# MoE round tail: joint PSUM tensor, merged last-expert adds, later position of those adds, and earlier token-row copies

A Trainium2 kernel in raw Bass, reviewed for correctness before it was run.

## The reference

~~~python
import math
import jax, jax.numpy as jnp
from jax import lax
import numpy as np
D_MODEL = 1024
BATCH = 1
SEQ = 256
DEPTH = 2
DEC_BATCH = 8
DEC_SEQ = 4
PAST_LEN = 1024
PAGE_SIZE = 128
HG_HEADS = 4
HG_DIM = 128
HG_WIDTH = HG_HEADS * HG_DIM
SSM_HEADS = 8
SSM_HEAD_DIM = 64
SSM_WIDTH = SSM_HEADS * SSM_HEAD_DIM
SSM_GROUPS = 2
SSM_STATE = 128
SSM_CONV = 4
SSM_CONV_DIM = SSM_WIDTH + 2 * SSM_GROUPS * SSM_STATE
ATT_WINDOWS = (128, 512, 2048)
ATT_DILATIONS = (1, 4, 16)
ATT_N_GROUPS = 3
ATT_HEADS = 4
ATT_HEAD_DIM = 64
ATT_WIDTH = ATT_HEADS * ATT_HEAD_DIM
ATT_KEYS = 128
ATT_BLOCK = 128
ATT_SCALE = ATT_HEAD_DIM ** -0.5
SCAN_CHUNK = 64
OFF_HG = 0
OFF_SSM = OFF_HG + 4 * HG_WIDTH
OFF_ATT = OFF_SSM + SSM_WIDTH + SSM_CONV_DIM + SSM_HEADS
OFF_GATE = OFF_ATT + ATT_N_GROUPS * 3 * ATT_WIDTH
N_IN = OFF_GATE + 3 * D_MODEL
D_FF = 11 * D_MODEL // 4
N_EXPERTS = 8
TOP_K = 2
D_FF_EXPERT = 7 * D_MODEL // 2
N_DENSE = (DEPTH + 1) // 2
N_MOE = DEPTH // 2
EPS = 1e-6
kernel_name = 'hybrid_hgrn2_ssd_dilated_decoder_step'
def rms_norm(x, gain):
    xf = x.astype(jnp.float32)
    y = xf * lax.rsqrt(jnp.mean(xf * xf, axis=-1, keepdims=True) + EPS)
    return (y * gain.astype(jnp.float32)).astype(x.dtype)
def _pad_time(a, pad):
    return jnp.pad(a, [(0, 0), (0, pad)] + [(0, 0)] * (a.ndim - 2))
def _to_chunks(a, c):
    b, l = a.shape[:2]
    return jnp.moveaxis(a.reshape((b, l // c, c) + a.shape[2:]), 1, 0)
def _from_chunks(a):
    n, b, c = a.shape[:3]
    return jnp.moveaxis(a, 0, 1).reshape((b, n * c) + a.shape[3:])
def hgrn2_recurrence(q, k, logf, v, s0):
    L = q.shape[1]
    c = min(SCAN_CHUNK, L)
    pad = (-L) % c
    qs, ks, fs, vs = [_to_chunks(_pad_time(a.astype(jnp.float32), pad), c) for a in (q, k, logf, v)]
    causal = jnp.tril(jnp.ones((c, c), dtype=bool))
    def step(S, inp):
        qc, kc, fc, vc = inp
        G = jnp.cumsum(fc, axis=1)
        rel = jnp.where(causal[None, :, :, None, None], G[:, :, None] - G[:, None, :], -jnp.inf)
        attn = jnp.einsum('bthd,bshd,btshd->bhts', qc, kc, jnp.exp(rel))
        o = (jnp.einsum('bhts,bshv->bthv', attn, vc)
             + jnp.einsum('bthd,bhdv->bthv', qc * jnp.exp(G), S))
        g_last = G[:, -1]
        k_dec = kc * jnp.exp(g_last[:, None] - G)
        S = jnp.exp(g_last)[..., None] * S + jnp.einsum('bshd,bshv->bhdv', k_dec, vc)
        return S, o
    S, o = lax.scan(step, s0.astype(jnp.float32), (qs, ks, fs, vs))
    return _from_chunks(o)[:, :L], S
def ssd_recurrence(x, dt, a, bm, cm, h0):
    b, L, H, P = x.shape
    G, N = bm.shape[2], bm.shape[3]
    R = H // G
    c = min(SCAN_CHUNK, L)
    pad = (-L) % c
    x = x.reshape(b, L, G, R, P)
    dt = dt.reshape(b, L, G, R)
    xs, dts, bs, cs = [_to_chunks(_pad_time(t.astype(jnp.float32), pad), c) for t in (x, dt, bm, cm)]
    la = a.astype(jnp.float32).reshape(G, R)
    causal = jnp.tril(jnp.ones((c, c), dtype=bool))
    def step(h, inp):
        xc, dtc, bc, cc = inp
        cum = jnp.cumsum(dtc * la, axis=1)
        rel = jnp.where(causal[None, :, :, None, None], cum[:, :, None] - cum[:, None, :], -jnp.inf)
        cb = jnp.einsum('btgn,bsgn->btsg', cc, bc)
        w = cb[..., None] * jnp.exp(rel) * dtc[:, None]
        y = jnp.einsum('btsgr,bsgrp->btgrp', w, xc)
        y = y + jnp.einsum('btgn,bgrpn->btgrp', cc, h) * jnp.exp(cum)[..., None]
        c_last = cum[:, -1]
        w_in = jnp.exp(c_last[:, None] - cum) * dtc
        h = jnp.exp(c_last)[..., None, None] * h + jnp.einsum('bsgrp,bsgn,bsgr->bgrpn', xc, bc, w_in)
        return h, y
    h, y = lax.scan(step, h0.astype(jnp.float32).reshape(b, G, R, P, N), (xs, dts, bs, cs))
    y = _from_chunks(y)[:, :L].reshape(b, L, H, P)
    return y, h.reshape(b, H, P, N)
def causal_dwconv(prefix, u, w, bias):
    L = u.shape[1]
    full = jnp.concatenate([prefix.astype(u.dtype), u], axis=1)
    y = bias
    for j in range(SSM_CONV):
        y = y + full[:, j:j + L] * w[j]
    return y, full[:, -(SSM_CONV - 1):]
def dilated_attention_prompt(q, k, v, dil):
    b, L, H, D = q.shape
    M = L // dil
    P = min(ATT_BLOCK, M)
    Mp = -(-M // P) * P
    nb = Mp // P
    def classes(a):
        return jnp.pad(a.reshape(b, M, dil, H, D), ((0, 0), (0, Mp - M), (0, 0), (0, 0), (0, 0)))
    def band(a):
        ap = jnp.pad(a, ((0, 0), (P, 0), (0, 0), (0, 0), (0, 0)))
        prev = ap[:, :Mp].reshape(b, nb, P, dil, H, D)
        cur = ap[:, P:].reshape(b, nb, P, dil, H, D)
        return jnp.concatenate([prev, cur], axis=2)
    qb = classes(q).reshape(b, nb, P, dil, H, D)
    kb = band(classes(k))
    vb = band(classes(v)).astype(jnp.float32)
    s = jnp.einsum('bnqrhd,bnkrhd->bnrhqk', qb, kb, preferred_element_type=jnp.float32) * ATT_SCALE
    iq = jnp.arange(P)[:, None]
    ik = jnp.arange(2 * P)[None, :]
    dist = P + iq - ik
    blk = jnp.arange(nb)[:, None, None]
    valid = (dist >= 0) & (dist <= ATT_KEYS) & (blk * P - P + ik >= 0)
    s = jnp.where(valid[None, :, None, None], s, -jnp.inf)
    m = jnp.max(s, axis=-1, keepdims=True)
    p = jnp.exp(s - m)
    den = jnp.sum(p, axis=-1, keepdims=True)
    o = jnp.einsum('bnrhqk,bnkrhd->bnqrhd', p, vb) / jnp.transpose(den, (0, 1, 4, 2, 3, 5))
    lse = jnp.transpose((m + jnp.log(den))[..., 0], (0, 1, 4, 2, 3))
    o = o.reshape(b, Mp, dil, H, D)[:, :M].reshape(b, L, H, D)
    lse = lse.reshape(b, Mp, dil, H)[:, :M].reshape(b, L, H)
    return o, lse
def dilated_attention_sample(q, k, v, buf, dil):
    wb, S = buf.shape[1], q.shape[1]
    keys = jnp.concatenate([buf[:, :, 0].astype(k.dtype), k], axis=1)
    vals = jnp.concatenate([buf[:, :, 1].astype(v.dtype), v], axis=1)
    idx = wb + jnp.arange(S)[:, None] - dil * jnp.arange(ATT_KEYS + 1)[None, :]
    valid = idx >= 0
    idx = jnp.maximum(idx, 0)
    kg = keys[:, idx]
    vg = vals[:, idx].astype(jnp.float32)
    s = jnp.einsum('bshd,bsjhd->bshj', q, kg, preferred_element_type=jnp.float32) * ATT_SCALE
    s = jnp.where(valid[None, :, None, :], s, -jnp.inf)
    m = jnp.max(s, axis=-1, keepdims=True)
    p = jnp.exp(s - m)
    den = jnp.sum(p, axis=-1, keepdims=True)
    o = jnp.einsum('bshj,bsjhd->bshd', p, vg) / den
    return o, (m + jnp.log(den))[..., 0]
def token_mixers(h, lb, w_in, hg_norm, conv_w, conv_b, dt_bias, a_log, d_skip, ssm_norm,
                 q_norm, k_norm, w_out_hg, w_out_ssm, w_out_att, w_o,
                 hg_s0, ssm_h0, conv_prefix, kv_bufs):
    b, L, _ = h.shape
    proj = h @ w_in
    hq, hf, hi, hg = jnp.split(proj[..., OFF_HG:OFF_SSM], 4, axis=-1)
    heads = lambda t: t.reshape(b, L, HG_HEADS, HG_DIM)
    fgate = lb + (1.0 - lb) * jax.nn.sigmoid(hf.astype(jnp.float32))
    o_hg, s_hg = hgrn2_recurrence(heads(jax.nn.silu(hq)), heads(1.0 - fgate),
                                  heads(jnp.log(fgate)), heads(hi), hg_s0)
    y_hg = (rms_norm(o_hg, hg_norm) * jax.nn.silu(heads(hg).astype(jnp.float32)))
    y_hg = y_hg.reshape(b, L, HG_WIDTH).astype(h.dtype)
    ssm = proj[..., OFF_SSM:OFF_ATT]
    z = ssm[..., :SSM_WIDTH]
    xbc = ssm[..., SSM_WIDTH:SSM_WIDTH + SSM_CONV_DIM]
    dt_raw = ssm[..., SSM_WIDTH + SSM_CONV_DIM:]
    xbc_c, conv_state = causal_dwconv(conv_prefix, xbc, conv_w, conv_b)
    xbc_c = jax.nn.silu(xbc_c)
    gn = SSM_GROUPS * SSM_STATE
    xs = xbc_c[..., :SSM_WIDTH].reshape(b, L, SSM_HEADS, SSM_HEAD_DIM)
    bm = xbc_c[..., SSM_WIDTH:SSM_WIDTH + gn].reshape(b, L, SSM_GROUPS, SSM_STATE)
    cm = xbc_c[..., SSM_WIDTH + gn:].reshape(b, L, SSM_GROUPS, SSM_STATE)
    dt = jax.nn.softplus(dt_raw.astype(jnp.float32) + dt_bias.astype(jnp.float32))
    a = -jnp.exp(a_log.astype(jnp.float32))
    y, s_ssm = ssd_recurrence(xs, dt, a, bm, cm, ssm_h0)
    y = y + d_skip.astype(jnp.float32)[:, None] * xs.astype(jnp.float32)
    y_ssm = rms_norm(y.reshape(b, L, SSM_WIDTH) * jax.nn.silu(z.astype(jnp.float32)), ssm_norm)
    y_ssm = y_ssm.astype(h.dtype)
    att = proj[..., OFF_ATT:OFF_GATE].reshape(b, L, ATT_N_GROUPS, 3, ATT_HEADS, ATT_HEAD_DIM)
    outs, lses, new_kv = [], [], []
    for g in range(ATT_N_GROUPS):
        qg = rms_norm(att[:, :, g, 0], q_norm[g])
        kg = rms_norm(att[:, :, g, 1], k_norm[g])
        vg = att[:, :, g, 2]
        if kv_bufs is None:
            o, lse = dilated_attention_prompt(qg, kg, vg, ATT_DILATIONS[g])
            keep = min(ATT_WINDOWS[g], L)
            new_kv.append(jnp.stack([kg, vg], axis=2)[:, L - keep:])
        else:
            o, lse = dilated_attention_sample(qg, kg, vg, kv_bufs[g], ATT_DILATIONS[g])
            new_kv.append(jnp.stack([kg, vg], axis=2))
        outs.append(o)
        lses.append(lse)
    wts = jax.nn.softmax(jnp.stack(lses), axis=0)
    y_att = jnp.sum(wts[..., None] * jnp.stack(outs), axis=0)
    y_att = y_att.reshape(b, L, ATT_WIDTH).astype(h.dtype)
    gates = jax.nn.sigmoid(proj[..., OFF_GATE:].astype(jnp.float32)).reshape(b, L, 3, D_MODEL)
    mixed = (gates[:, :, 0] * (y_hg @ w_out_hg)
             + gates[:, :, 1] * (y_ssm @ w_out_ssm)
             + gates[:, :, 2] * (y_att @ w_out_att))
    out = mixed.astype(h.dtype) @ w_o
    return out, (s_hg, s_ssm, conv_state, new_kv[0], new_kv[1], new_kv[2])
def swiglu(h, w_up, w_down):
    g, u = jnp.split(h @ w_up, 2, axis=-1)
    return (jax.nn.silu(g) * u) @ w_down
def moe_swiglu(h, w_router, w_up, w_down):
    logits = jnp.einsum('bld,de->ble', h, w_router, preferred_element_type=jnp.float32)
    top_v, top_i = lax.top_k(logits, TOP_K)
    top_w = jax.nn.softmax(top_v, axis=-1)
    combine = jnp.sum(top_w[..., None] * jax.nn.one_hot(top_i, N_EXPERTS, dtype=jnp.float32), axis=-2)
    out = jnp.zeros(h.shape, jnp.float32)
    for e in range(N_EXPERTS):
        out = out + combine[..., e:e + 1] * swiglu(h, w_up[e], w_down[e])
    return out.astype(h.dtype)
def setup_inputs(seed: int = 0) -> dict:
    key = jax.random.key(seed)
    ks = iter(jax.random.split(key, 40))
    f32 = jnp.float32
    nrm = lambda shape, scale: scale * jax.random.normal(next(ks), shape, f32)
    gain = lambda shape: 1.0 + 0.02 * jax.random.normal(next(ks), shape, f32)
    kv_shape = lambda w: (DEPTH, DEC_BATCH, min(w, PAST_LEN), 2, ATT_HEADS, ATT_HEAD_DIM)
    dt0 = jnp.exp(jax.random.uniform(next(ks), (DEPTH, SSM_HEADS), f32, math.log(1e-3), math.log(0.1)))
    dt_bias = dt0 + jnp.log(-jnp.expm1(-dt0))
    a_log = jnp.log(jax.random.uniform(next(ks), (DEPTH, SSM_HEADS), f32, 1.0, 16.0))
    return {
        'x_prompt': nrm((BATCH, SEQ, D_MODEL), 1.0),
        'x_sample': nrm((DEC_BATCH, DEC_SEQ, D_MODEL), 1.0),
        'state_hgrn': nrm((DEPTH, DEC_BATCH, HG_HEADS, HG_DIM, HG_DIM), 0.5),
        'state_ssm': nrm((DEPTH, DEC_BATCH, SSM_HEADS, SSM_HEAD_DIM, SSM_STATE), 0.3),
        'state_conv': nrm((DEPTH, DEC_BATCH, SSM_CONV - 1, SSM_CONV_DIM), 1.0),
        'cache_kv_w128': nrm(kv_shape(ATT_WINDOWS[0]), 1.0),
        'cache_kv_w512': nrm(kv_shape(ATT_WINDOWS[1]), 1.0),
        'cache_kv_w2048': nrm(kv_shape(ATT_WINDOWS[2]), 1.0),
        'w_in': nrm((DEPTH, D_MODEL, N_IN), D_MODEL ** -0.5),
        'mix_norm': gain((DEPTH, D_MODEL)),
        'hgrn_lb_logits': nrm((DEPTH, HG_WIDTH), 1.0),
        'hgrn_norm': gain((DEPTH, HG_DIM)),
        'ssm_conv_w': nrm((DEPTH, SSM_CONV, SSM_CONV_DIM), SSM_CONV ** -0.5),
        'ssm_conv_b': nrm((DEPTH, SSM_CONV_DIM), 0.02),
        'ssm_dt_bias': dt_bias,
        'ssm_a_log': a_log,
        'ssm_d': gain((DEPTH, SSM_HEADS)),
        'ssm_norm': gain((DEPTH, SSM_WIDTH)),
        'att_q_norm': gain((DEPTH, ATT_N_GROUPS, ATT_HEAD_DIM)),
        'att_k_norm': gain((DEPTH, ATT_N_GROUPS, ATT_HEAD_DIM)),
        'w_out_hgrn': nrm((DEPTH, HG_WIDTH, D_MODEL), HG_WIDTH ** -0.5),
        'w_out_ssm': nrm((DEPTH, SSM_WIDTH, D_MODEL), SSM_WIDTH ** -0.5),
        'w_out_att': nrm((DEPTH, ATT_WIDTH, D_MODEL), ATT_WIDTH ** -0.5),
        'w_o': nrm((DEPTH, D_MODEL, D_MODEL), D_MODEL ** -0.5),
        'ffn_norm': gain((DEPTH, D_MODEL)),
        'w_ffn_up': nrm((N_DENSE, D_MODEL, 2 * D_FF), D_MODEL ** -0.5),
        'w_ffn_down': nrm((N_DENSE, D_FF, D_MODEL), D_FF ** -0.5),
        'w_router': nrm((N_MOE, D_MODEL, N_EXPERTS), D_MODEL ** -0.5),
        'w_moe_up': nrm((N_MOE, N_EXPERTS, D_MODEL, 2 * D_FF_EXPERT), D_MODEL ** -0.5),
        'w_moe_down': nrm((N_MOE, N_EXPERTS, D_FF_EXPERT, D_MODEL), D_FF_EXPERT ** -0.5),
    }
def reference(x_prompt, x_sample, state_hgrn, state_ssm, state_conv, cache_kv_w128, cache_kv_w512,
              cache_kv_w2048, w_in, mix_norm, hgrn_lb_logits, hgrn_norm, ssm_conv_w, ssm_conv_b,
              ssm_dt_bias, ssm_a_log, ssm_d, ssm_norm, att_q_norm, att_k_norm, w_out_hgrn, w_out_ssm,
              w_out_att, w_o, ffn_norm, w_ffn_up, w_ffn_down, w_router, w_moe_up, w_moe_down):
    lb_soft = jax.nn.softmax(hgrn_lb_logits.astype(jnp.float32), axis=0)
    lb_table = jnp.cumsum(lb_soft, axis=0) - lb_soft[0]
    def run(x, layer_state):
        new_states = []
        for l in range(DEPTH):
            hg_s0, ssm_h0, conv_prefix, kv_bufs = layer_state(l, x.shape[0], x.dtype)
            h = rms_norm(x, mix_norm[l])
            mix_out, st = token_mixers(h, lb_table[l], w_in[l], hgrn_norm[l], ssm_conv_w[l], ssm_conv_b[l],
                                       ssm_dt_bias[l], ssm_a_log[l], ssm_d[l], ssm_norm[l],
                                       att_q_norm[l], att_k_norm[l], w_out_hgrn[l], w_out_ssm[l],
                                       w_out_att[l], w_o[l], hg_s0, ssm_h0, conv_prefix, kv_bufs)
            x = x + mix_out
            h = rms_norm(x, ffn_norm[l])
            if l % 2 == 0:
                x = x + swiglu(h, w_ffn_up[l // 2], w_ffn_down[l // 2])
            else:
                x = x + moe_swiglu(h, w_router[l // 2], w_moe_up[l // 2], w_moe_down[l // 2])
            new_states.append(st)
        return x, [jnp.stack(f) for f in zip(*new_states)]
    def fresh_state(l, b, dtype):
        return (jnp.zeros((b, HG_HEADS, HG_DIM, HG_DIM), jnp.float32),
                jnp.zeros((b, SSM_HEADS, SSM_HEAD_DIM, SSM_STATE), jnp.float32),
                jnp.zeros((b, SSM_CONV - 1, SSM_CONV_DIM), dtype),
                None)
    def cached_state(l, b, dtype):
        return (state_hgrn[l], state_ssm[l], state_conv[l],
                (cache_kv_w128[l], cache_kv_w512[l], cache_kv_w2048[l]))
    y_prompt, (p_hgrn, p_ssm, p_conv, p_kv128, p_kv512, p_kv2048) = run(x_prompt, fresh_state)
    y_sample, (s_hgrn, s_ssm, s_conv, s_kv128, s_kv512, s_kv2048) = run(x_sample, cached_state)
    return (y_prompt, y_sample, p_hgrn, p_ssm, p_conv, p_kv128, p_kv512, p_kv2048,
            s_hgrn, s_ssm, s_conv, s_kv128, s_kv512, s_kv2048)
_drawn_inputs = setup_inputs
def setup_inputs(seed=0):
    import zlib
    import numpy as np
    out = dict(_drawn_inputs(seed))
    spreads = {}
    factors = {'hgrn_norm': 2.814, 'ssm_d': 2.881, 'att_q_norm': 7.192, 'att_k_norm': 3.927}
    for name, (base, spread) in spreads.items():
        noise = np.random.default_rng([zlib.crc32(name.encode()), seed]).standard_normal(out[name].shape)
        drawn = base * np.exp(spread * noise) if base else spread * noise
        out[name] = __import__('jax').numpy.asarray(drawn.astype(out[name].dtype))
    for name, factor in factors.items():
        out[name] = (out[name] * factor).astype(out[name].dtype)
    return out
~~~

## The kernel before

This version passed the check below.

Parts that the change does not touch are left out, as marked.

~~~python
from contextlib import ExitStack
import concourse.bass as bass
from concourse import mybir
F32 = mybir.dt.float32
I32 = mybir.dt.int32
U32 = mybir.dt.uint32
ALU = mybir.AluOpType
ACT = mybir.ActivationFunctionType
AX = mybir.AxisListType
P = 128
D = 1024
KT = D // P
TP, DB, DS = 256, 8, 4
TS = DB * DS
T = TP + TS
DEPTH = 2
HH, SH, AH = 4, 8, 4
AG = 3
CONV = 4
TAIL = CONV - 1
NEXP = 8
FF = 11 * D // 4
FE = 7 * D // 2
NDT = FF // P
EPS = 1e-6
NEG = -1e30
LN_MIN = 1e-19
SCALE = 64 ** -0.5
OFF_SSM = 4 * HH * P
OFF_DT = OFF_SSM + 512 + 1024
OFF_ATT = OFF_DT + SH
N_IN = OFF_ATT + AG * 3 * 256 + 3 * D
BLK = [(0, 128), (128, 128), (256, 32)]
LEVELS = [1, 2, 4, 8, 16, 32, 64, 128]
PADW = TAIL + TP
PADT = PADW + DB * (TAIL + DS)
CW = PADT - TAIL
SLAB = 2048
RING = 4
ESLAB = 4608
MRING = 7
CAP = 96
OFF_END = 8192.0
TT = CAP // 32
FA, FB = 512, 384
V_MIX, V_FFN, V_CW, V_CB, V_SN, V_HN, V_LB, V_QN, V_KN, V_N = 0, 8, 16, 48, 56, 60, 61, 65, 68, 71
NS_HG, NS_SSM, NS_AG, NS_OUT, NS_WO = 8, 6, 21, 5, 4
N_PROJ = 2 * (NS_HG + NS_SSM + NS_AG)
AT_VTOK, AT_LEVEL, AT_SAME, AT_DT, AT_KD, AT_CTAIL, AT_HG_ST, AT_TOKC = 14, 19, 20, 27, 35, 36, 37, 39
AT_HEAD, AT_QK, AT_HG_MEAN = (38, 40, 43, 45), (42, 49, 62), 47
AT_XTOK, AT_BTOK, AT_EVENT, AT_SSM_ST, AT_STATE, AT_SSM_MEAN, AT_KV = 50, 51, 52, 54, (55, 58, 61, 64), 67, 69
QK_BANKS = ((4, 0, 2, 1), (0, 1, 2, 4), (0, 1, 2, 3))
GATE0 = 46
NKEY = 128 + 4 * 128 + 4 * 64 + AG * TS
NS_MIX = NS_HG + NS_SSM + NS_AG + NS_OUT + NS_WO
NS_DUP, NS_DDN = NDT, 2 * KT
NS_DENSE = NS_DUP + NS_DDN
SIG_MAX = 2.0 ** 62
PER = dict(
# ... lines 60 to 71 left out
FFN_PER = dict(f_gained=8, f_squared=8, f_summed=1, f_rstd=1, f_ready=8)
def hybrid_decoder(nc, x_prompt, x_sample, state_hgrn, state_ssm, state_conv, cache_kv_w128, cache_kv_w512,
# ... lines 74 to 77 left out
                   s_hgrn, s_ssm, s_conv, s_kv128, s_kv512, s_kv2048):
    ctx = ExitStack()
    with ctx:
        def sb(name, shape, dt=F32):
            return ctx.enter_context(nc.sbuf_tensor(name, shape, dt))
        def sem(name):
            return ctx.enter_context(nc.semaphore(name))
# ... lines 85 to 113 left out
        G = view(arena, A0, 4, T)
# ... lines 115 to 176 left out
        first_pick = view(arena, 5376, TT, CAP)
        xrow = [xT[:, :, :].rearrange("p k t -> p (k t)")[:, D * b:D * b + D] for b in range(2)]
        xrow.append(view(arena, 5888, D))
        ylo = [eslot[0][:, 0:D], eslot[0][:, D:2 * D], eslot[1][:, 0:D]]
        yhi = [eslot[0][:, 2 * D:3 * D], eslot[0][:, 3 * D:4 * D], eslot[1][:, D:2 * D]]
# ... lines 182 to 194 left out
        two = lambda i: view(arena, 10236 + 6 * i, 3, 2)
        order2, first_slot, rank2, near, place, weight2, masked = (two(i) for i in range(7))
        slot_row = two(7).bitcast(I32)
        hi_7, hi_at = arena[:, 10284:10287], arena[:, 10287:10290]
# ... lines 199 to 210 left out
        PT = [[arena[:, 17664:18048], arena[:, 18048:18432]], [arena[:, 18432:18816], over[:, 4736:5120]]]
# ... lines 212 to 220 left out
        own_row = sb("own_row", [P, 2, 4 * DS])
        amask = sb("amask", [P, 2, 3 * P])
        smask = sb("smask", [P, P])
        rmask = sb("rmask", [P, DS])
        nmask = sb("nmask", [P, AG * TS])
        hmask = sb("hmask", [P, 2 * AH])
        tmask = sb("tmask", [P, 2 * DS])
        reset = sb("reset", [P, T])
        iota = sb("iota", [P, P])
        steps = sb("steps", [P, 5 * T])
        dts = steps[0:SH, :].rearrange("p (i t) -> p i t", i=5)
        cum_below = steps[32:32 + SH, 2 * T:3 * T]
        hg = [view(arena, 2688, TT, KT, 32), view(steps, 0, TT, KT, 32)]
        last_cols = [view(arena, 10368, T), view(arena, 10368 + T, T), view(steps, KT * CAP, T)]
        kb_far = [v[:, 5:7, :] for v in whole] + [view(steps, 0, 2, 256), view(over, 1280, 2, 256)]
        vecs = sb("vecs", [P, DEPTH, V_N])
        lb = sb("lb", [P, DEPTH, 2, 4])
        hv = sb("hv", [SH, DEPTH, 3])
        wdt = sb("wdt", [P, KT, SH])
        dskip = sb("dskip", [P, DEPTH, 4])
        ep = sb("ep", [P, 4, TS])
        col = sb("col", [P, 40])
        eps = sb("eps", [P, 1])
        lbe = sb("lbe", [P, DEPTH, 4])
        bank = [ctx.enter_context(nc.psum_tensor(f"bank{i}", [P, 512], F32)) for i in range(8)]
        signals = {name: sem(name) for name in PER | FFN_PER}
        raised = dict.fromkeys(PER | FFN_PER, 0)
        def at(name, L, k=1):
            return signals[name], L * PER[name] + k
        def at_norm(name, L, which, k=1):
            if which == 0:
                return at(name, L, k)
            return signals[FFN_NAME[name]], k
        def norm_signal(name, which):
            return FFN_NAME[name] if which else name
        FFN_NAME = dict(x_gained="f_gained", x_squared="f_squared", x_summed="f_summed", rstd_ready="f_rstd", h_ready="f_ready")
        def up(name):
            raised[name] += 1
            return signals[name], 1
        bank_filled = [sem(f"bank_filled{i}") for i in range(8)]
        bank_drained = [sem(f"bank_drained{i}") for i in range(8)]
        slab_in = [sem(f"slab_in{i}") for i in range(RING)]
        st_out = sem("st_out")
        ident_ready, consts_ready, vecs_in, x_in = map(sem, ("ident_ready", "consts_ready", "vecs_in", "x_in"))
        lb_ready, wdt_in, cstate_in, stored = map(sem, ("lb_ready", "wdt_in", "cstate_in", "stored"))
        s0_in = [sem(f"s0_in{i}") for i in range(2)]
        h0_in = [sem(f"h0_in{i}") for i in range(2)]
        conv_out, kv_out = [0] * DEPTH, [0] * DEPTH
        up_exp, a_ready, lb_exp = map(
# ... lines 270 to 428 left out
        for b in range(3):
            for k in range(2):
                job(("xrow", b, k), ((5, 6), (7, 3), (0, 1))[b][k])
        def filled(key):
            b, n = jobs[key]
# ... lines 434 to 439 left out
        KEY_BUFFER = [0, 1, 2, 0, 1, 2, 0, 1]
        VALUE_BUFFER = [6, 2, 0, 1, 3, 4, 7, 5]
# ... lines 442 to 488 left out
        xslots = nc.dram_tensor("xslots", (NEXP * CAP, D), F32).ap()
        yslots = nc.dram_tensor("yslots", (NEXP * CAP, D), F32).ap()
# ... lines 491 to 496 left out
        LOOP = dict(m_slab=21, m_exp=2 * TT, m_gated=2 * TT, m_hid=2 * TT, m_hidT=2 * TT, m_y=2)
        loop_signals = {name: sem(name) for name in LOOP}
        loop_raised = dict.fromkeys(LOOP, 0)
        (w_router_in, rounds_ready, dve_loop, top_apart, top_exp, chosen_ready, router_x, router_sq, token_rstd) = map(
            sem, ("w_router_in", "rounds_ready", "dve_loop", "top_apart", "top_exp", "chosen_ready", "router_x",
                  "router_sq", "token_rstd"))
        (x_seeded, tok_half0, tok_half1, slots_ready, x_scattered, x_here, y_out, y_added, out_stored,
         wait_passed) = map(
            sem, ("x_seeded", "tok_half0", "tok_half1", "slots_ready", "x_scattered", "x_here", "y_out", "y_added",
                  "out_stored", "wait_passed"))
        router_summed = sem("router_summed")
        tok_scaled, picked, gathered, first_here, row_turned, last_picked, last_turned, last_copied, last_rows = map(
            sem, ("tok_scaled", "picked", "gathered", "first_here", "row_turned", "last_picked", "last_turned",
                  "last_copied", "last_rows"))
        rows_back = sem("rows_back")
        NDVE = 11
# ... lines 513 to 519 left out
        def advance(eng, *names):
            for name in names:
                eng.sem_inc(loop_signals[name], LOOP[name])
        eslabs = []
        for part in ("A", "B"):
# ... lines 525 to 529 left out
        PERSLOT = len(eslabs) // MRING
# ... lines 531 to 543 left out
        def _(sp):
# ... lines 545 to 562 left out
            def load_cache(L, which, b):
# ... lines 564 to 569 left out
                for e in range(2):
                    sp.dma_start(kb_far[i][64 * e:64 * e + 64], c2048[:, e:4:2, which, :]).then_inc(k_in[i], 16)
            for b, (t0, n) in enumerate(BLK):
                src = x_prompt[0, t0:t0 + n, :] if t0 < TP else x_sample.rearrange("b i d -> (b i) d")
                sp.dma_start(arena[0:n, b * D:(b + 1) * D], src).then_inc(x_in, 16)
# ... lines 575 to 666 left out
            sp.dma_start(wr, w_router[0].rearrange("(k p) e -> p k e", p=P)).then_inc(w_router_in, 16)
            weights_until(len(slabs))
            up_v = w_moe_up[0].rearrange("e (k p) n -> p e k n", p=P)
            down_v = w_moe_down[0].rearrange("e (k p) n -> p e k n", p=P)
            end = sp.alloc_register("sp_rounds")
            with sp.Fori(0, end) as r:
                for e in range(NEXP):
                    it = expert(r, e)
                    for n, (kind, k0, nk) in enumerate(eslabs):
                        if n >= MRING:
                            sp.wait_ge(*eslab_used(it, n - MRING))
                        else:
                            sp.wait_ge(*eslab_used(it - 1, n - MRING + len(eslabs)))
                        if kind == "d":
                            src = down_v[:, e, k0:k0 + nk, :]
                        else:
                            w = 4 * (FA if kind[1] == "A" else FB)
                            col0 = (FE if kind[0] == "u" else 0) + (0 if kind[1] == "A" else 4 * FA)
                            src = up_v[:, e, k0:k0 + nk, col0:col0 + w]
                        sp.dma_start(eslab_view(n), src).then_inc(slab_here[n % MRING], 16)
                    if e == 1:
                        load_rounds(sp, end)
                for b, (t0, n) in enumerate(BLK):
                    dst = y_prompt[0, t0:t0 + n, :] if t0 < TP else y_sample.rearrange("b i d -> (b i) d")
                    sp.wait_ge(y_added, 18 * r + 10 + 4 * b)
                    sp.dma_start(dst, xrow[b][0:n, :]).then_inc(out_stored, 16)
            sp.wait_ge(stored, 16 * stores[0])
            sp.wait_ge(st_out, 16 * 2 * DEPTH)
            for i in range(2):
                sp.wait_ge(s0_in[i], 16 * 4 * DEPTH)
                sp.wait_ge(h0_in[i], 16 * 4 * DEPTH)
        @block.gpsimd
        def _(pool):
            count = [0]
            def step(ins):
                count[0] += 1
                ins.then_inc(pool_order, 1)
                pool.wait_ge(pool_order, count[0])
            def say(ins, name, L, k=1):
                ins.then_inc(*up(name))
                pool.wait_ge(*at(name, L, k))
            gp = nc.gpsimd
            step(gp.memset(ident[:, :], 0.0))
            gp.affine_select(out=ident[:, :], in_=ident[:, :], compare_op=ALU.not_equal, fill=1.0, base=0,
                             pattern=[[-1, P]], channel_multiplier=1).then_inc(ident_ready, 1)
            pool.wait_ge(ident_ready, 1)
            step(gp.memset(ones[:, :], 1.0))
            step(gp.memset(eps[:, :], EPS))
            step(gp.memset(pairs[:, :], 0.0))
# ... lines 716 to 821 left out
            with pool.Fori(0, end) as r:
                pool.wait_ge(slots_ready, r + 1)
                pool.wait_ge(tok_scaled, 3 * r + 3)
                pool.sem_inc(wait_passed, 1)
                for b, (t0, n) in enumerate(BLK):
                    for k in range(2):
                        put_rows(xslots, slot_row[0:n, b, k:k + 1], htok[0:n, b, :]).then_inc(x_scattered, 16)
# ... lines 829 to 831 left out
                pool.wait_ge(*lat("m_slab", last, 16))
                pool.sem_inc(wait_passed, 1)
                for b, (t0, n) in enumerate(BLK):
                    get_rows(ylo[b][0:n, :], slot_row[0:n, b, 0:1], yslots).then_inc(rows_back, 16)
                    get_rows(yhi[b][0:n, :], slot_early[0:n, b:b + 1], yslots).then_inc(rows_back, 16)
        @block.tensor
        def _(pe):
# ... lines 839 to 841 left out
            def open_bank(key):
# ... lines 843 to 845 left out
                if n > 0:
                    pe.wait_ge(bank_drained[b], n)
                return bank[b]
            def close_bank(ins, key):
                ins.then_inc(bank_filled[jobs[key][0]], 1)
# ... lines 851 to 1046 left out
            def ssd_b_rows(L):
                for b in range(2):
                    yield from token_rows(("btok", L, b), xs, b, (4, 5))
                for g in range(2):
                    acc = open_bank(("cb", L, g))
                    B, C = xs[:, 4 + g, :], xs[:, 6 + g, :]
# ... lines 1053 to 1348 left out
            def mixer(L):
# ... lines 1350 to 1418 left out
                for s in range(NS_WO):
                    w = take_slab(KT, 256)
                    for i in range(2):
# ... lines 1422 to 1428 left out
                        if L == DEPTH - 1 and s == 0 and i == 0:
                            pe.sem_inc(loop_signals["m_slab"], 2)
                        m = 2 * s + i
                        if L == DEPTH - 1 and m > 0:
# ... lines 1433 to 1436 left out
            def router_tile(m):
# ... lines 1438 to 1441 left out
                pe.wait_ge(router_x, m + 1)
                for b, (t0, n) in enumerate(BLK):
                    ins = put(acc[0:n, 8 * b:8 * b + 8], hT[:, m, t0:t0 + n], wr[:, m, :], m == 0 and b == 0,
                              m == KT - 1 and b == 2)
                if m == KT - 1:
                    close_bank(ins, ("logits", 0))
                for b, (t0, n) in enumerate(BLK):
                    key = ("htok", b, m // 4)
                    rows = open_bank(key) if m % 4 == 0 else psum(key)
# ... lines 1451 to 1483 left out
            pe.wait_ge(x_in, 48)
            for b, (t0, n) in enumerate(BLK):
                for k in range(2):
                    acc = open_bank(("xin", b, k))
# ... lines 1488 to 1500 left out
            def turn_rows(b):
                t0, n = BLK[b]
                for k in range(2):
                    acc = open_bank(("xrow", b, k))
                    for i in range(4):
                        ins = turn(acc[0:n, P * i:P * i + P], xT[:, 4 * k + i, t0:t0 + n])
                    close_bank(ins, ("xrow", b, k))
            sums = open_bank(("sums", 0))
            pe.wait_ge(router_summed, KT - 1)
            for b, (t0, n) in enumerate(BLK):
                ins = put(sums[0:n, b:b + 1], xsq[:, 0, t0:t0 + n], ones[:, 0:1], b == 0, b == 2)
            close_bank(ins, ("sums", 0))
            pe.wait_ge(*drained(("wo", 1, KT - 1)))
            pe.sem_inc(loop_signals["m_slab"], LOOP["m_slab"] - 18)
            turn_rows(0)
            turn_rows(1)
            acc = open_bank(("rank", 0))
            pe.wait_ge(chosen_ready, 1)
            for b, (t0, n) in enumerate(BLK):
                for c in range(b + 1):
                    rows = P if c < b else n
                    to = ones[0:P, 0:n] if c < b else causal[0:n, 0:n]
                    put(acc[0:n, 8 * b:8 * b + 8], to, chosen[0:rows, c, :], b == 0, False)
            for b, (t0, n) in enumerate(BLK):
                ins = put(acc[0:1, 32:32 + NEXP], ones[0:n, 0:1], chosen[0:n, b, :], False, b == 2)
            close_bank(ins, ("rank", 0))
# ... lines 1527 to 1532 left out
            with pe.Fori(0, end) as r:
# ... lines 1534 to 1536 left out
                for k in range(KT):
                    for b, (t0, n) in enumerate(BLK):
                        for q in range(4):
                            ins = put(bank[first_bank[k // 4]][32 * q:32 * q + 32, CAP * (k % 4):CAP * (k % 4) + CAP],
                                      htokv[0:n, b, q, 32 * k:32 * k + 32], first_pick[0:n, b, :], b == 0, b == 2)
                    if k % 4 == 3:
                        ins.then_inc(gathered, 1)
                for b in range(3):
                    for k in range(2):
                        pe.wait_ge(*drained(("xrow", b, k)))
                for e in range(NEXP):
                    it = expert(r, e)
                    def turn_last(b):
                        for tb, (t0, nt) in enumerate(BLK):
                            ins = turn(bank[y_bank[b % 2]][:, t0:t0 + nt], last_pick[0:nt, tb, b, :])
                        ins.then_inc(last_turned, 1)
                    def slab_product(n, out):
# ... lines 1554 to 1557 left out
                        for i in range(nk):
                            k = k0 + i
                            strips = w[:, i, :].rearrange("p (j q c) -> p q j c", q=4, c=32)
                            for b in range(TT):
                                for q in range(4):
                                    acc = bank[out[b]][32 * q:32 * q + 32, 0:f].rearrange("t (j c) -> t j c", c=32)
                                    ins = put(acc, hg[e % 2][:, b, k, :], strips[:, q], k == 0, k == KT - 1)
                        ins.then_inc(*lup("m_slab"))
                    def slab_down(n):
# ... lines 1567 to 1569 left out
                        for i in range(4):
                            t = 4 * c + i
                            for b in range(TT):
                                for o in range(4):
                                    ins = put(bank[y_bank[b // 2]][32 * o:32 * o + 32, 256 * (b % 2):256 * (b % 2) + 256],
                                              hidT[:, b, t, :], w[:, i, 256 * o:256 * o + 256],
                                              t == 0 and b % 2 == 0, t == 27)
# ... lines 1577 to 1589 left out
                            pe.wait_ge(last_picked, 3 * r + 3)
                            turn_last(0)
                            turn_last(1)
                        if e == NEXP - 1 and n == 7:
                            pe.wait_ge(last_copied, 3 * r + 1)
                            turn_last(2)
                    pe.wait_ge(*lat("m_gated", it, TT))
                    for n in range(8, 11):
                        slab_product(n, gate_bank)
                    pe.wait_ge(*lat("m_hid", it, TT))
                    for n in range(11, 14):
                        slab_product(n, up_bank)
                    if e == NEXP - 1:
                        pe.wait_ge(last_copied, 3 * r + 3)
                    pe.wait_ge(*lat("m_y", it - 1, 2))
                    pe.wait_ge(*lat("m_hidT", it, TT))
                    for n in range(14, 21):
                        slab_down(n)
                        if n == 17:
                            pe.wait_ge(*lat("m_hidT", it, 2 * TT))
                    if e == 0:
                        load_rounds(pe, end)
                for tb, (t0, nt) in enumerate(BLK):
                    if tb == 2:
                        pe.wait_ge(y_added, 18 * r + 10)
                        pe.sem_inc(wait_passed, 1)
                    for b in range(TT):
                        if tb == 0 and b != 1:
                            pe.wait_ge(*lat("m_y", expert(r, NEXP - 1), 1 + b // 2))
                        for o in range(4):
                            rows = slice(32 * o, 32 * o + 32)
                            acc = bank[(o, 4 + o, o)[tb]][0:nt, 256 * (tb // 2):256 * (tb // 2) + 256]
                            ins = put(acc, last_cols[b][rows, t0:t0 + nt], yb[rows, b, :], b == 0, b == TT - 1)
                    ins.then_inc(last_rows, 1)
        @block.scalar
        def _(act):
            count = [0]
            def step(ins):
                count[0] += 1
                ins.then_inc(act_order, 1)
                act.wait_ge(act_order, count[0])
            def say(ins, name, L, k=1):
                ins.then_inc(*up(name))
                act.wait_ge(*at(name, L, k))
            def say_norm(ins, name, L, which, k=1):
                ins.then_inc(*up(norm_signal(name, which)))
                act.wait_ge(*at_norm(name, L, which, k))
            def empty(ins, key):
                ins.then_inc(bank_drained[jobs[key][0]], 1)
                act.wait_ge(*drained(key))
            def fn(out, in_, f, **kw):
                return nc.scalar.activation(out, in_, f, **kw)
            def copy_out(out, key, src):
                act.wait_ge(*filled(key))
                empty(fn(out, src, ACT.Copy), key)
            def halve_out(out, key, src):
                act.wait_ge(*filled(key))
                empty(fn(out, src, ACT.Copy, scale=0.5), key)
            def features_mean(L, which):
# ... lines 1649 to 1745 left out
            def attention(L):
                act.wait_ge(*at("ssm_done", L))
                for g in range(AG):
                    for b, (t0, n) in enumerate(BLK):
                        key = ("kvtok", L, g, b)
                        copy_out(kvtok[0:n, b, g, :], key, psum(key)[0:n, :])
# ... lines 1752 to 1913 left out
            for L in range(DEPTH):
# ... lines 1915 to 1927 left out
                for k, src in enumerate((ssm_dt_bias, ssm_a_log, ssm_d)):
                    act.dma_start(hv[:, L, k:k + 1], src[L].rearrange("(h a) -> h a", a=1)).then_inc(vecs_in, 16)
            for b, (t0, n) in enumerate(BLK):
                for k in range(2):
                    key = ("xin", b, k)
# ... lines 1933 to 1936 left out
                key = ("vecs", L)
                act.wait_ge(*filled(key))
                step(fn(vecs[:, L, 0:V_CW], psum(key)[:, 0:V_CW], ACT.Copy))
                step(fn(vecs[:, L, V_CW:V_SN], psum(key)[:, V_CW:V_SN], ACT.Copy, scale=0.5))
                empty(fn(vecs[:, L, V_SN:V_N], psum(key)[:, V_SN:V_N], ACT.Copy), key)
            for L in range(DEPTH):
                mixer(L)
                if L == 0:
                    dense(L)
            def token_copies(half):
                for b, (t0, n) in enumerate(BLK):
                    key = ("htok", b, half)
                    act.wait_ge(*filled(key))
                    out = htokv[0:n, b, :, P * half:P * half + P].rearrange("t g (k f) -> t k g f", k=4)
                    src = psum(key)[0:n, :].rearrange("t (k g f) -> t k g f", k=4, g=4)
                    ins = fn(out, src, ACT.Copy)
                    ins.then_inc((tok_half0, tok_half1)[half], 1)
                    act.wait_ge((tok_half0, tok_half1)[half], b + 1)
                    act.sem_inc(bank_drained[jobs[key][0]], 1)
            for m in range(KT):
                act.wait_ge(*drained(("wo", 1, m)))
                ins = fn(xsq[:, m, :], xT[:, m, :], ACT.Square)
                ins.then_inc(router_sq, 1)
                act.wait_ge(router_sq, m + 1)
                if m == 5:
                    token_copies(0)
            step(fn(t_ln[:, 0:1], eps[:, :], ACT.Ln))
            key = ("sums", 0)
            act.wait_ge(*filled(key))
            step(fn(t_ln[:, 0:2], psum(key)[:, 0:2], ACT.Ln, scale=1.0 / D, bias=eps[:, :]))
            empty(fn(t_ln[0:TS, 2:3], psum(key)[0:TS, 2:3], ACT.Ln, scale=1.0 / D, bias=eps[0:TS, :]), key)
            ins = fn(t_rstd, t_ln, ACT.Exp, scale=-0.5)
            ins.then_inc(token_rstd, 1)
            token_copies(1)
            act.wait_ge(token_rstd, 1)
            act.wait_ge(top_apart, 1)
            ins = fn(rw[:, 0, :], rw[:, 0, :], ACT.Exp)
            ins.then_inc(top_exp, 1)
            act.wait_ge(top_exp, 1)
            act.wait_ge(*filled(("xrow", 2, 1)))
            for b, (t0, n) in enumerate(BLK):
                for k in range(2):
                    key = ("xrow", b, k)
                    copy_out(xrow[b][0:n, 512 * k:512 * k + 512], key, psum(key)[0:n, :])
            advance(act, "m_exp", "m_y")
            end = act.alloc_register("act_rounds")
            def load_rows(e):
                for q, src in enumerate(slots_of(xslots, e)):
                    act.dma_start(hraw[32 * q:32 * q + 32, :].rearrange("p (b c) -> p b c", b=TT), src).then_inc(x_here, 16)
# ... lines 1986 to 1988 left out
            with act.Fori(0, end) as r:
                for i in range(2):
                    act.wait_ge(gathered, 2 * r + i + 1)
                    fn(hg[0][:, :, 4 * i:4 * i + 4, :].rearrange("p f k t -> p k f t"),
                       bank[(2, 4)[i]][:, 0:4 * CAP].rearrange("p (k f t) -> p k f t", k=4, f=TT), ACT.Copy
                       ).then_inc(first_here, 1)
                for b, (t0, n) in enumerate(BLK):
                    fn(htok[0:n, b, :], htok[0:n, b, :], ACT.Copy, scale=pick_scale[0:n, b:b + 1]).then_inc(tok_scaled, 1)
                act.wait_ge(tok_scaled, 3 * r + 3)
                act.sem_inc(wait_passed, 1)
                act.wait_ge(x_scattered, 96 * (r + 1))
                load_rows(1)
                for e in range(NEXP):
                    it = expert(r, e)
                    def gate_exp(part):
# ... lines 2004 to 2006 left out
                        for b in range(TT):
                            fn(ex[:, b, :], bank[b][:, 0:f], ACT.Tanh, scale=0.5).then_inc(*lup("m_exp"))
                    if 0 < e < NEXP - 1:
                        act.wait_ge(row_turned, 7 * r + e)
                        load_rows(e + 1)
                    gate_exp("A")
                    if e == NEXP - 1:
                        for b in range(TT):
                            act.wait_ge(last_turned, 3 * r + b + 1)
                            fn(last_cols[b], bank[6 + b % 2][:, 0:T], ACT.Copy).then_inc(last_copied, 1)
                    gate_exp("B")
                    if e == 0:
                        load_rounds(act, end)
                    act.wait_ge(*lat("m_slab", it, done_after["d"]))
                    yf = yb.rearrange("p b n -> p (b n)")
                    fn(yf[:, 0:512], bank[6][:, :], ACT.Copy).then_inc(*lup("m_y"))
                    fn(yf[:, 512:768], bank[7][:, 0:256], ACT.Copy).then_inc(*lup("m_y"))
                    if e < NEXP - 1:
                        act.wait_ge(*lat("m_y", it, 2))
# ... lines 2026 to 2028 left out
        def _(dve):
# ... lines 2030 to 2337 left out
            def sample_rows(L):
                near, far = ("sS", L, 0), ("sS", L, 1)
                dve.wait_ge(*filled(far))
                def by_residue(v):
                    return v.rearrange("p (r k) -> p r k", r=4)
                def masked(at0, key, c0, n, mask, residues):
                    out, src = kv_rows[:, at0:at0 + n], psum(key)[:, c0:c0 + n]
                    if residues:
# ... lines 2346 to 2583 left out
            empty(ve.tensor_copy(lg[0:TS, 2, :], psum(key)[0:TS, 16:24]), key)
            for b, (t0, n) in enumerate(BLK):
                step(ve.max(top[0:n, b, :], lg[0:n, b, :]))
                step(ve.max_index(topi[0:n, b, :], top[0:n, b, :], lg[0:n, b, :]))
# ... lines 2588 to 2617 left out
            def pick_first(step):
                step(tt(rank_0, rank2[:, :, 0], lo_0, ALU.mult))
                for b, (t0, n) in enumerate(BLK):
                    ve.tensor_scalar(first_pick[0:n, b, :].rearrange("p (f t) -> p f t", f=TT),
                                     iota[0:n, 1:CAP + 1].rearrange("p (t f) -> p f t", f=TT), rank_0[0:n, b:b + 1],
# ... lines 2623 to 2649 left out
            for b in range(3):
                dve.wait_ge(*drained(("xrow", b, 1)))
            advance(dve, "m_gated", "m_hid", "m_hidT")
            end = dve.alloc_register("dve_rounds")
            def add_expert(b, rows, weight):
                n = BLK[b][1]
                ve.scalar_tensor_tensor(xrow[b][0:n, :], rows[b][0:n, :], weight, xrow[b][0:n, :],
                                        ALU.mult, ALU.add).then_inc(y_added, 1)
            with dve.Fori(0, end) as r:
                order = [0]
# ... lines 2660 to 2663 left out
                def turn_expert(e):
                    dve.wait_ge(x_here, 64 * (7 * r + e))
                    ve.transpose(hg[e % 2].rearrange("p b k t -> p (b k t)"), hraw).then_inc(row_turned, 1)
                lstep(tt(masked, weight2, near, ALU.mult))
                lstep(ve.scalar_tensor_tensor(early2, hi_7, 0.0, masked[:, :, 1], ALU.is_equal, ALU.mult))
                for e in range(NEXP):
                    it = expert(r, e)
                    def gate(part):
                        ex, f, k0 = (exA, FA, 0) if part == "A" else (exB, FB, TT)
                        for b in range(TT):
                            x = ex[:, b, :]
                            dve.wait_ge(*lat("m_exp", it, k0 + b + 1))
                            sigmoid_times(x, x, bank[b][:, 0:f]).then_inc(*lup("m_gated"))
                    def hidden(part):
                        ex, f, k0 = (exA, FA, 0) if part == "A" else (exB, FB, TT)
                        dve.wait_ge(*lat("m_gated", it, k0 + TT))
                        dve.wait_ge(*lat("m_slab", it, done_after["u" + part]))
                        for b in range(TT):
                            halved(ex[:, b, :], ex[:, b, :], bank[3 + b][:, 0:f], ALU.mult).then_inc(*lup("m_hid"))
                        t0 = 0 if part == "A" else 4 * FA // P
                        for b in range(TT):
                            dve.wait_ge(*lat("m_hid", it, k0 + b + 1))
                            ve.transpose(hidT[:, b, t0:t0 + f // 32, :].rearrange("p j t -> p (j t)"), ex[:, b, :]
                                         ).then_inc(*lup("m_hidT"))
                    gate("A")
                    if e < NEXP - 1:
                        turn_expert(e + 1)
                    else:
                        for b, (t0, n) in enumerate(BLK):
                            slots = iota[0:n, 1:CAP + 1].rearrange("p (t f) -> p f t", f=TT)
                            ve.tensor_scalar(last_pick[0:n, b, :, :].rearrange("p f (q t) -> p f q t", q=4),
                                             slots.unsqueeze(2).to_broadcast([n, TT, 4, 32]), rank_7[0:n, b:b + 1], None,
                                             ALU.is_equal).then_inc(last_picked, 1)
                    hidden("A")
                    gate("B")
                    hidden("B")
                    if e == 0:
                        load_rounds(dve, end)
                dve.wait_ge(rows_back, 96 * (r + 1))
                for b in range(3):
                    add_expert(b, ylo, masked[0:BLK[b][1], b, 0:1])
                for b in range(3):
                    dve.wait_ge(y_added, 18 * r + b + 1)
                    add_expert(b, yhi, early2[0:BLK[b][1], b:b + 1])
                dve.wait_ge(y_added, 18 * r + 6)
                for b, (t0, n) in enumerate(BLK):
                    dve.wait_ge(last_rows, 3 * r + b + 1)
                    for o in range(4):
                        x = xrow[b][0:n, 256 * o:256 * o + 256]
                        y = bank[(o, 4 + o, o)[b]][0:n, 256 * (b // 2):256 * (b // 2) + 256]
                        ve.scalar_tensor_tensor(x, y, masked[0:n, b, 1:2], x, ALU.mult, ALU.add).then_inc(y_added, 1)
                dve.wait_ge(tok_scaled, 3 * r + 3)
                lstep(ve.memset(pick_scale, 1.0))
                lstep(ve.tensor_scalar(rank2, rank2, float(-CAP), None, ALU.add))
                pick_first(lstep)
                to_slots(lstep, r + 2)
                dve.wait_ge(out_stored, 48 * (r + 1))
                assert order[0] == NDVE, order
        assert raised == {k: DEPTH * v for k, v in PER.items()} | FFN_PER, raised
        assert loop_raised == {k: NEXP * v for k, v in LOOP.items()}, loop_raised
_INS = ['x_prompt', 'x_sample', 'state_hgrn', 'state_ssm', 'state_conv', 'cache_kv_w128', 'cache_kv_w512',
        'cache_kv_w2048', 'w_in', 'mix_norm', 'hgrn_lb_logits', 'hgrn_norm', 'ssm_conv_w', 'ssm_conv_b',
        'ssm_dt_bias', 'ssm_a_log', 'ssm_d', 'ssm_norm', 'att_q_norm', 'att_k_norm', 'w_out_hgrn', 'w_out_ssm',
        'w_out_att', 'w_o', 'ffn_norm', 'w_ffn_up', 'w_ffn_down', 'w_router', 'w_moe_up', 'w_moe_down']
_OUTS = [(1, 256, 1024), (8, 4, 1024), (2, 1, 4, 128, 128), (2, 1, 8, 64, 128), (2, 1, 3, 1024),
         (2, 1, 128, 2, 4, 64), (2, 1, 256, 2, 4, 64), (2, 1, 256, 2, 4, 64),
         (2, 8, 4, 128, 128), (2, 8, 8, 64, 128), (2, 8, 3, 1024),
         (2, 8, 4, 2, 4, 64), (2, 8, 4, 2, 4, 64), (2, 8, 4, 2, 4, 64)]
def kernel(**inputs):
    import numpy as _np
    import concourse.bacc as _bacc
    from concourse import mybir as _mybir
    from concourse.bass_utils import run_bass_kernel_spmd as _run
    nc = _bacc.Bacc("TRN2", target_bir_lowering=False, num_devices=1)
    arrays, args = {}, []
    for name in _INS:
        a = _np.ascontiguousarray(inputs[name])
        arrays[f"in_{name}_dram"] = a
        args.append(nc.dram_tensor(f"in_{name}_dram", a.shape, _mybir.dt.from_np(a.dtype), kind="ExternalInput").ap())
    for i, shape in enumerate(_OUTS):
        args.append(nc.dram_tensor(f"out_{i}_dram", shape, _mybir.dt.float32, kind="ExternalOutput").ap())
# ... lines 2745 to 2748 left out
~~~

## The change

The eight PSUM banks become one tensor, so the last expert's result for a token block, which lies in four banks, can be added to the residual rows by one VectorE instruction instead of four. VectorE prepares the next round's slots before these adds, so that work overlaps TensorE's final products. `y_added` shrinks from 18 to 9 counts per round, and TensorE waits for the last add before it begins another round. ScalarE also copies the first half of the token rows one router tile earlier.

~~~diff
--- before.py
+++ after.py
@@ -241,9 +241,10 @@
         ep = sb("ep", [P, 4, TS])
         col = sb("col", [P, 40])
         eps = sb("eps", [P, 1])
         lbe = sb("lbe", [P, DEPTH, 4])
-        bank = [ctx.enter_context(nc.psum_tensor(f"bank{i}", [P, 512], F32)) for i in range(8)]
+        banks = ctx.enter_context(nc.psum_tensor("bank", [P, 8, 512], F32))
+        bank = [banks[:, i, :] for i in range(8)]
         signals = {name: sem(name) for name in PER | FFN_PER}
         raised = dict.fromkeys(PER | FFN_PER, 0)
         def at(name, L, k=1):
             return signals[name], L * PER[name] + k
@@ -687,9 +688,9 @@
                     if e == 1:
                         load_rounds(sp, end)
                 for b, (t0, n) in enumerate(BLK):
                     dst = y_prompt[0, t0:t0 + n, :] if t0 < TP else y_sample.rearrange("b i d -> (b i) d")
-                    sp.wait_ge(y_added, 18 * r + 10 + 4 * b)
+                    sp.wait_ge(y_added, 9 * r + 7 + b)
                     sp.dma_start(dst, xrow[b][0:n, :]).then_inc(out_stored, 16)
             sp.wait_ge(stored, 16 * stores[0])
             sp.wait_ge(st_out, 16 * 2 * DEPTH)
             for i in range(2):
@@ -1610,9 +1611,9 @@
                     if e == 0:
                         load_rounds(pe, end)
                 for tb, (t0, nt) in enumerate(BLK):
                     if tb == 2:
-                        pe.wait_ge(y_added, 18 * r + 10)
+                        pe.wait_ge(y_added, 9 * r + 7)
                         pe.sem_inc(wait_passed, 1)
                     for b in range(TT):
                         if tb == 0 and b != 1:
                             pe.wait_ge(*lat("m_y", expert(r, NEXP - 1), 1 + b // 2))
@@ -1620,8 +1621,10 @@
                             rows = slice(32 * o, 32 * o + 32)
                             acc = bank[(o, 4 + o, o)[tb]][0:nt, 256 * (tb // 2):256 * (tb // 2) + 256]
                             ins = put(acc, last_cols[b][rows, t0:t0 + nt], yb[rows, b, :], b == 0, b == TT - 1)
                     ins.then_inc(last_rows, 1)
+                pe.wait_ge(y_added, 9 * r + 9)
+                pe.sem_inc(wait_passed, 1)
         @block.scalar
         def _(act):
             count = [0]
             def step(ins):
@@ -1957,9 +1960,9 @@
                 act.wait_ge(*drained(("wo", 1, m)))
                 ins = fn(xsq[:, m, :], xT[:, m, :], ACT.Square)
                 ins.then_inc(router_sq, 1)
                 act.wait_ge(router_sq, m + 1)
-                if m == 5:
+                if m == 4:
                     token_copies(0)
             step(fn(t_ln[:, 0:1], eps[:, :], ACT.Ln))
             key = ("sums", 0)
             act.wait_ge(*filled(key))
@@ -2702,22 +2705,21 @@
                 dve.wait_ge(rows_back, 96 * (r + 1))
                 for b in range(3):
                     add_expert(b, ylo, masked[0:BLK[b][1], b, 0:1])
                 for b in range(3):
-                    dve.wait_ge(y_added, 18 * r + b + 1)
+                    dve.wait_ge(y_added, 9 * r + b + 1)
                     add_expert(b, yhi, early2[0:BLK[b][1], b:b + 1])
-                dve.wait_ge(y_added, 18 * r + 6)
-                for b, (t0, n) in enumerate(BLK):
-                    dve.wait_ge(last_rows, 3 * r + b + 1)
-                    for o in range(4):
-                        x = xrow[b][0:n, 256 * o:256 * o + 256]
-                        y = bank[(o, 4 + o, o)[b]][0:n, 256 * (b // 2):256 * (b // 2) + 256]
-                        ve.scalar_tensor_tensor(x, y, masked[0:n, b, 1:2], x, ALU.mult, ALU.add).then_inc(y_added, 1)
+                dve.wait_ge(y_added, 9 * r + 6)
                 dve.wait_ge(tok_scaled, 3 * r + 3)
                 lstep(ve.memset(pick_scale, 1.0))
                 lstep(ve.tensor_scalar(rank2, rank2, float(-CAP), None, ALU.add))
                 pick_first(lstep)
                 to_slots(lstep, r + 2)
+                for b, (t0, n) in enumerate(BLK):
+                    dve.wait_ge(last_rows, 3 * r + b + 1)
+                    x = xrow[b][0:n, :].rearrange("t (o c) -> t o c", o=4)
+                    y = banks[0:n, (0, 4, 0)[b]:(4, 8, 4)[b], 256 * (b // 2):256 * (b // 2) + 256]
+                    ve.scalar_tensor_tensor(x, y, masked[0:n, b, 1:2], x, ALU.mult, ALU.add).then_inc(y_added, 1)
                 dve.wait_ge(out_stored, 48 * (r + 1))
                 assert order[0] == NDVE, order
         assert raised == {k: DEPTH * v for k, v in PER.items()} | FFN_PER, raised
         assert loop_raised == {k: NEXP * v for k, v in LOOP.items()}, loop_raised
~~~

## The check

The check is the build for the chip, then a run in the instruction-level simulator with its race detector on. The run must end, and the outputs must be finite and agree with the reference within bounds. The ways it can end:

A. it passes
B. a data race: two accesses to the same memory (SBUF, PSUM or DRAM) that nothing orders, a PSUM bank conflict among them
C. a semaphore race: a wait that different increments can meet, or an increment or clear that is not ordered with a wait and can change what the wait sees
D. deadlock or hang: instructions wait on each other for ever, whether the build finds the cycle, the simulator stops, or the run times out
E. NaN or inf turns up in an output or on the way
F. wrong values: finite, but they differ from the reference by more than the check allows
G. a read of memory that was never written or still holds another tile's data, or an access out of bounds
H. the build refuses the kernel: no space, an operand or instruction that the hardware rules do not allow, or a check of the builder such as low-precision accumulation
I. the chip stops the program with an error

## The review, before the run

**`y_added` counts.** Each round makes 3 `ylo` adds, 3 `yhi` adds and 3 last adds, which is 9. The `yhi` waits become `9 * r + b + 1`, and `9 * r + 6` closes both groups before `xrow` is updated in place again. SP waits for `9 * r + 7 + b`, exactly block b's last add. TensorE's block 2 waits for `9 * r + 7`, the add of block 0. One engine makes all increments in order, and no factor of 18 remains in the visible code.

**Banks against the joint read.** TensorE writes blocks 0, 1 and 2 to banks 0–3 columns 0:256, banks 4–7 columns 0:256, and banks 0–3 columns 256:512. The slices `(0, 4, 0)[b]:(4, 8, 4)[b]` with `256 * (b // 2)` give the same places.
- Block 0's read of banks 0–3 can overlap only TensorE's writes to banks 4–7.
- Block 2's writes to banks 0–3 wait for block 0's read. Block 1's read of banks 4–7 may run beside them without a shared bank.
- `last_rows` is raised on the last product of a block, and matmuls complete in order, so all four banks are complete.

**Next round's bank reuse.** `pick_first` now raises `picked` before the last adds, so that signal no longer proves to TensorE that the banks are free. The next gather writes banks 2 and 4. The new `pe.wait_ge(y_added, 9 * r + 9)` at the end of TensorE's body closes this. ScalarE follows through `gathered`. Pool needs the next round's `tok_scaled`. SP's own `y_added` waits precede its next weight loads over `ylo` and `yhi`.

**Deadlock.** The last adds need `last_rows`. Block 2's products need only block 0's add, and the new wait follows all products. The moved slot work needs `tok_scaled`, raised early in the round. There is no cycle.

**Moved VectorE work.** It no longer follows all of `last_rows`, so it may run beside the final down products and last-row products, which read `hidT`, `yb` and `last_cols`.
- Its visible writes are `pick_scale`, `rank2`, `rank_0` and `first_pick` (arena 5376–5664). Two of the `last_cols` are at 10368–10944 and one is in `steps`.
- `slot_row` is rewritten only after `rows_back`, so the gather has finished with it.
- `pick_scale` is guarded by `tok_scaled`.
- The number of `lstep` calls is unchanged, so `NDVE` still holds.

**Least trusted place.** The last adds read `masked[0:n, b, 1:2]` after `to_slots`, whose body is not shown. If it used `masked` as scratch, the weights would be wrong. Separate `near` and `place` tensors exist, and `masked` sits beside `weight2` as the masked weight, so this is unlikely. The exact addresses of `yb` and `hidT` are also unseen.

**Operands.** `x` and `y` are both `[n, 4, 256]`. Only `y` is in PSUM, which respects the one-PSUM-tensor limit in the Trainium skill's "PSUM — Partial Sum Buffer". The skill's "Advanced Engine Details and Errata" allows an instruction to read several banks. All starts are partition 0. Each matmul output still lies inside one 2 KiB bank of the joint tensor. `banks[:, i, :]` is an access pattern that slices and rearranges like the arena views used elsewhere. Total PSUM size is the same.

**`token_copies(0)` at `m == 4`.** It waits for the banks filled by router tile 3, and the copies still wait on `filled`. ScalarE has already raised `router_sq` to 5, so VectorE can drain output tiles 4 and 5 and supply `router_x` 4. Wo tiles 6 and 7 were already outstanding at `m == 5` and read the same activations as tile 5, so no new activation overlap appears. The order of router tiles on TensorE is partly hidden, but `m > 0` suggests a lag of one tile.

**Numerics.** The same elementwise products and sums are made on the same data, and no new uninitialised read appears.

Chances: A 81%, B 5%, C 2%, D 3%, E 1%, F 4%, G 1%, H 3%, I 0%.

Forecast: A.

## The result

The version passed the check. It also gave the right result on a Trainium2 chip.

## An earlier try

An earlier version of this change failed with a data race:

~~~text
PsumBankConflict: PSUM bank conflict (core 0): DVE READ(bank) and the earlier PE WRITE(bank) both use PSUM bank 0, partitions 0-31, and nothing orders them: the earlier instruction is PE instruction #10021 and engine DVE is only synchronized with PE instructions through #10000. Two engines may not access one 2048-byte PSUM bank within the same 32-partition quadrant at the same time, reads included and whether or not their bytes overlap (here partitions 0-31 on PE and 0-127 on DVE): the bank is one single-ported RAM per partition and the hardware does not arbitrate. On trn2 the NEFF runs to completion and NRT reports TRAINIUM_NC_ERROR_TYPE_PSUM_COLLISION (NRT_EXEC_COMPLETED_WITH_ERR, code 1004), a colliding read can return corrupted data and a colliding Activation or DVE write is mostly dropped; measured for every pairing of a PE write, an Activation read or write and a DVE read or write in one block, clean across quadrants and across banks. Order the two with a semaphore wait, or put them on different banks. (neuron-cc's scheduler fences such pairs, in a pass concourse does not run; Tile serializes the accesses to each PSUM bank.)
[cut]
~~~

From that version to this one:

~~~diff
--- before.py
+++ after.py
@@ -1605,18 +1605,21 @@
                     pe.wait_ge(*lat("m_y", it - 1, 2))
                     pe.wait_ge(*lat("m_hidT", it, TT))
                     for n in range(14, 21):
                         slab_down(n)
                         if n == 17:
                             pe.wait_ge(*lat("m_hidT", it, 2 * TT))
                     if e == 0:
                         load_rounds(pe, end)
                 for tb, (t0, nt) in enumerate(BLK):
+                    if tb == 2:
+                        pe.wait_ge(y_added, 9 * r + 7)
+                        pe.sem_inc(wait_passed, 1)
                     for b in range(TT):
                         if tb == 0 and b != 1:
                             pe.wait_ge(*lat("m_y", expert(r, NEXP - 1), 1 + b // 2))
                         for o in range(4):
                             rows = slice(32 * o, 32 * o + 32)
                             acc = bank[(o, 4 + o, o)[tb]][0:nt, 256 * (tb // 2):256 * (tb // 2) + 256]
                             ins = put(acc, last_cols[b][rows, t0:t0 + nt], yb[rows, b, :], b == 0, b == TT - 1)
                     ins.then_inc(last_rows, 1)
                 pe.wait_ge(y_added, 9 * r + 9)
~~~

## Which parts matter

Each of these was run through the same check:

- the change without its part at lines 1624 to 1624 (from `@block.scalar`) of the kernel before: passed the check
- the change without its part at lines 2706 to 2720 (from `dve.wait_ge(y_added, 18 * r + b + 1)`) of the kernel before: failed with a data race ("RaceCondition: Single-core race (core 0) / READ(xT) without proper synchronization with prior op WRITE(xT) which is DVE instruction #1187, but this READ is only synchronized with DVE instructions through #1186. The current op is SDMA packets on HWDGE queue of SP (qSPDynamicHW) engines 0,1,2,3,4,5,6,7,8,9,10,11,12,13,14,15 (#512 on engine 0). / Prior Instruction I-18853 : DVE TensorScalarPtr out=[dt.float32@xT_set+256:[[2304, 128], [1, 256]]] in=[dt.float32@bank_set+512:[[4096, 128], [1, 256]], dt.float32@mem_set+10273:[[43392, 128], [1, 1]], dt.float32@x")

## Why

**Banks between TensorE and VectorE.** A token block's last-expert result lies in banks 0–3 (blocks 0 and 2, in different column halves) or banks 4–7 (block 1). One VectorE instruction now reads four banks: `y = banks[0:n, (0, 4, 0)[b]:(4, 8, 4)[b], 256 * (b // 2):256 * (b // 2) + 256]`.

- Block 0's read starts after its `last_rows` increment and can overlap only writes to banks 4–7.
- Block 2's products return to banks 0–3, so they must wait for that read. `pe.wait_ge(y_added, 9 * r + 7)` does this: six earlier adds plus block 0's add.
- Block 1's read of banks 4–7 then shares no bank with block 2's writes.

The earlier try decides this. It differs from this version only by lacking the `tb == 2` wait and the `wait_passed` increment after it, and it failed with `PsumBankConflict`. The tool names bank 0, with partitions 0–31 on PE and 0–127 on DVE. Block 2 has 32 rows and block 0 has 128, so this is block 2's write against block 0's read.

The numbers fit too. A block makes 3 × 4 = 12 products. If #10000 ends block 0 and each product is one instruction, #10021 is the ninth product of block 2, which is `b = 2`, `o = 0`, in bank 0. Using different columns did not help, because the rule is per bank and quadrant, as the Trainium skill's "PSUM — Partial Sum Buffer" states.

**`y_added` counts.** A round now raises 3 + 3 + 3 = 9. SP waits for `9 * r + 7 + b`, TensorE for `9 * r + 7` and `9 * r + 9`, and VectorE for `9 * r + b + 1` and `9 * r + 6`.

The run without the VectorE part shows what a mismatch does. That engine's code still had 3 + 3 + 12 = 18 increments per round, while SP waited for 9-based counts. In the first round the count 7 is met by the first of block 0's four adds. The tool reports a store reading `xT` against the DVE write at `xT_set+256`, which is `xrow[0]` columns 256:512, the second of the four. The store was ordered only through the instruction before it.

**Slot work before the last adds.** `pick_first` and `to_slots` now precede adds that still read `masked[0:n, b, 1:2]`. Those adds run in every round, so an overwritten `masked` would spoil any first round; the correct output speaks against it. `dve.wait_ge(tok_scaled, 3 * r + 3)` still guards the memset of `pick_scale`.

**The end of TensorE's round.** `pick_first` raises `picked`, and that signal now comes before the last adds, so it can no longer show TensorE that the banks are free for the next gather into banks 2 and 4. `pe.wait_ge(y_added, 9 * r + 9)` gives that order explicitly. The version without this wait passed, however. Either no second round ran with these inputs, or lines left out already order the gather; the evidence does not say which. No run shown is known to have reached a second round without the wait.

**Not separated by any run.** `token_copies(0)` at `m == 4` was not run on its own. Its own `filled` waits order its reads, and the whole version ended and passed. The joint tensor was also not tried alone, but the failing partial run reads `bank_set+512` with a pitch of 4096, so single-bank access patterns into it build and run.

## On a chip

The chip run gave the right result for the inputs used. The Trainium skill's "PSUM — Partial Sum Buffer" says the chip does not arbitrate bank collisions, so the waits have to keep the accesses apart there; one right run does not by itself show that they are complete. How many rounds the inputs cause is not shown, so it is not known whether later rounds were run on either.

## The review in hindsight

The forecast was right. The deciding step was pairing the banks by token block: "Block 2's writes to banks 0–3 wait for block 0's read". The earlier try without that wait failed at exactly this pair. The recount of `y_added` to 9 per round, with every 18-based wait converted, was the second deciding step, and the partial run confirms that a mismatch races.

One point stays open at the end of TensorE's body. The review says the new wait "closes this", and in the code the wait does order the next round's bank reuse. The version without it also passed, so the check does not show that it is needed. The review did not ask whether a second round runs with these inputs, and TensorE's first loop lines, which might already order the gather, are left out.

The doubt about `masked` being overwritten by `to_slots` was reasonable while that body is left out. The passing run answers it, because the last adds read `masked` after `to_slots` in every round.

## What to carry to other kernels

When several small PSUM reads become one read over many banks, list for each read the banks it holds and which later writes return to those banks, even in other columns, and find the wait that orders them. When the number of increments per loop trip changes, recompute every wait on that semaphore on every engine, because a mismatch can let a wait pass early, which here showed up as a race on the data, or can keep it from ever passing. A part whose removal still passes may guard only trips that the inputs never reach, so a pass does not prove it superfluous.
